# A change to a kernel

A Trainium2 kernel in raw Bass. Each change is traced through the code before it is run; then its result is given, and at the end why.

## The inputs

From the reference program:

~~~python
D_MODEL = 1024
BATCH = 1
SEQ = 512
DEPTH = 2
DEC_BATCH = 8
DEC_SEQ = 8
PAST_LEN = 4096
PAGE_SIZE = 128
N_A_LAYERS = DEPTH // 2
N_B_LAYERS = DEPTH - N_A_LAYERS
D_RNN = D_MODEL
RG_BLOCKS = 8
RG_BLOCK_W = D_RNN // RG_BLOCKS
CONV_W = 4
RG_C = 8.0
HEAD_DIM = 64
N_HEADS = D_MODEL // HEAD_DIM
N_KV_HEADS = 4
GROUP = N_HEADS // N_KV_HEADS
WINDOW = 128
ROPE_THETA = 10000.0
N_KEYS = 128
N_EXPERTS = N_KEYS * N_KEYS
PEER_HEADS = 8
PEER_TOPK = 16
D_KEY = 256
PEER_CHUNK = 128
EPS = 1e-6
kernel_name = 'yoco_rglru_swa_sink_peer_step'
_drawn_inputs = setup_inputs
def setup_inputs(seed: int = 0) -> dict:
    key = jax.random.key(seed)
    ks = jax.random.split(key, 32)
    f32 = jnp.float32
    def nrm(k, shape, scale):
        return jax.random.normal(k, shape, f32) * scale
    def gain(k, shape):
        return 1.0 + 0.02 * jax.random.normal(k, shape, f32)
    na, nb = N_A_LAYERS, N_B_LAYERS
    a0 = jax.random.uniform(ks[10], (na, D_RNN), f32, 0.9, 0.999)
    return {
        'x_prompt': nrm(ks[0], (BATCH, SEQ, D_MODEL), 1.0),
        'x_sample': nrm(ks[1], (DEC_BATCH, DEC_SEQ, D_MODEL), 1.0),
        'state_conv': nrm(ks[2], (na, DEC_BATCH, CONV_W - 1, D_RNN), 1.0),
        'state_h': nrm(ks[3], (na, DEC_BATCH, D_RNN), 0.5),
        'cache_k': nrm(ks[4], (DEC_BATCH, WINDOW, N_KV_HEADS, HEAD_DIM), 1.0),
        'cache_v': nrm(ks[5], (DEC_BATCH, WINDOW, N_KV_HEADS, HEAD_DIM), 1.0),
        'rg_norm': gain(ks[6], (na, D_MODEL)),
        'rg_w_in': nrm(ks[7], (na, D_MODEL, 2 * D_RNN), D_MODEL ** -0.5),
        'rg_conv_w': nrm(ks[8], (na, CONV_W, D_RNN), CONV_W ** -0.5),
        'rg_conv_b': nrm(ks[9], (na, D_RNN), 0.02),
        'rg_wa': nrm(ks[11], (na, RG_BLOCKS, RG_BLOCK_W, RG_BLOCK_W), RG_BLOCK_W ** -0.5),
        'rg_ba': nrm(ks[12], (na, D_RNN), 0.02),
        'rg_wx': nrm(ks[13], (na, RG_BLOCKS, RG_BLOCK_W, RG_BLOCK_W), RG_BLOCK_W ** -0.5),
        'rg_bx': nrm(ks[14], (na, D_RNN), 0.02),
        'rg_lambda': jnp.log(a0) - jnp.log1p(-a0),
        'rg_w_out': nrm(ks[15], (na, D_RNN, D_MODEL), D_RNN ** -0.5),
        'kv_norm': gain(ks[16], (D_MODEL,)),
        'w_kv': nrm(ks[17], (D_MODEL, 2 * N_KV_HEADS * HEAD_DIM), D_MODEL ** -0.5),
        'attn_norm': gain(ks[18], (nb, D_MODEL)),
        'w_q': nrm(ks[19], (nb, D_MODEL, N_HEADS * HEAD_DIM), D_MODEL ** -0.5),
        'sinks': nrm(ks[20], (nb, N_HEADS), 1.0),
        'w_o': nrm(ks[21], (nb, N_HEADS * HEAD_DIM, D_MODEL), (N_HEADS * HEAD_DIM) ** -0.5),
        'ffn_norm': gain(ks[22], (DEPTH, D_MODEL)),
        'peer_wq': nrm(ks[23], (DEPTH, D_MODEL, PEER_HEADS * D_KEY), D_MODEL ** -0.5),
        'peer_subkeys': nrm(ks[24], (DEPTH, 2, N_KEYS, D_KEY // 2), (D_KEY // 2) ** -0.5),
        'peer_u': nrm(ks[25], (DEPTH, N_EXPERTS, D_MODEL), D_MODEL ** -0.5),
        'peer_v': nrm(ks[26], (DEPTH, N_EXPERTS, D_MODEL), 0.1),
        'final_norm': gain(ks[27], (D_MODEL,)),
    }
def setup_inputs(seed=0):
    import zlib
    import numpy as np
    out = dict(_drawn_inputs(seed))
    spreads = {}
    factors = {'rg_ba': 8.0,
     'rg_bx': 7.859,
     'kv_norm': 2.856,
     'attn_norm': 8.0,
     'sinks': 12.006,
     'ffn_norm': 5.47,
     'final_norm': 9.624}
    for name, (base, spread) in spreads.items():
        noise = np.random.default_rng([zlib.crc32(name.encode()), seed]).standard_normal(out[name].shape)
        drawn = base * np.exp(spread * noise) if base else spread * noise
        out[name] = __import__('jax').numpy.asarray(drawn.astype(out[name].dtype))
    for name, factor in factors.items():
        out[name] = (out[name] * factor).astype(out[name].dtype)
    return out
~~~

## The kernel

This version passes the check below. Parts that the changes do not touch are left out, as marked.

~~~python
from contextlib import ExitStack
import concourse.bass as bass
from concourse import mybir
F32 = mybir.dt.float32
F32R = mybir.dt.float32r
U32 = mybir.dt.uint32
ALU = mybir.AluOpType
ACT = mybir.ActivationFunctionType
X = mybir.AxisListType.X
P = 128
D = 1024
NC = D // P
TP, NB, TS = 512, 8, 8
T = TP + NB * TS
H2 = T // 2
TT = -(-T // P)
CW = 4
# ... lines 18 to 20 left out
NQB = TP // WIN
# ... lines 22 to 27 left out
NA = KEYS * DN // TP
SMP = NB * TS
# ... lines 30 to 42 left out
C_N = C_MS + WIN + TS
(N_RG, N_F0, N_KV, N_AT, N_F1, N_FIN) = (NC * i for i in range(6))
P_CW = 6 * NC
P_CB = P_CW + CW * NC
P_BA = P_CB + NC
P_BX = P_BA + NC
P_LAM = P_BX + NC
P_H0 = P_LAM + NC
P_SINK = P_H0 + NC * NB
P_SKS = P_SINK + NH
P_SK = P_SKS + 1
P_N = P_SK + 4 * KEYS
W_IN, W_A, W_X, W_OUT, W_PQ0, W_K, W_Q, W_O, W_PQ1, W_N = 0, 16, 17, 18, 26, 42, 44, 52, 60, 76
D_IN, D_A, D_X, D_OUT, D_PQ0, D_K, D_Q, D_O, D_PQ1, D_N = 0, 16, 24, 32, 40, 56, 58, 66, 74, 90
def tiles_made(w):
    if w < W_A:
        return w + 1
# ... lines 60 to 65 stand in the diff
EXP_S, EXP_T = 12, (22, 34, 54)
TURN_T = (32, 52, 66)
GROUP0, GROUPS_PER_TILE = 53, 1.4
SCR = 4
EARLY, LATE = (0, 1, 3), 2
HOTS = 24
GE = 8
PHID0_AT, PHID1_AT = 64, 4
KEPT = 8
DOTS_UP = 193
def turned_tile(n):
    return (n - KEPT) % KEYS
def groups_of(m):
    lo = min(int(max(0, m - GROUP0) * GROUPS_PER_TILE), DN // 4)
    hi = min(int(max(0, m + 1 - GROUP0) * GROUPS_PER_TILE), DN // 4)
    return range(lo, hi)
def gathers_by(m):
    if m < 7:
        n = 0
    elif m < 9:
        n = 4 * (m - 6)
    elif m < GROUP0:
# ... lines 88 to 102 left out
        self.eng, self.sem, self.n = eng, sem, 0
# ... lines 104 to 108 left out
class Span:
    def __init__(self, nc, at, end):
        self.nc, self.at, self.end = nc, at, end
    def take(self, name, shape, dt=F32):
        size = 4
        for n in shape[1:]:
            size *= n
        t = self.nc.alloc_sbuf_tensor_at(name, shape, dt, offset=self.at, align_bytes=32)
        self.at += -(-size // 32) * 32
        assert self.at <= self.end, (name, self.at, self.end)
        return t
SB_LO, SB_HI = 16512, 229344
def decoder(nc, xin, consts, params, wts, wv, stconv, kcT, kc, vc, uT, u, v,
            yT, convP, hOut, kNew, vNewP, vNewS, kKeep, vKeep, convS, gate_dram, s_dram):
    with ExitStack() as ctx:
        sems = {}
        def sem(name):
            if name not in sems:
                sems[name] = ctx.enter_context(nc.semaphore(name))
            return sems[name]
        ps = ctx.enter_context(nc.psum_tensor("ps", [P, 8, 512], F32))
        base = Span(nc, SB_LO, SB_HI)
        xT = base.take("xT", [P, NC, T])
        cst = base.take("cst", [P, C_COS])
        prm = base.take("prm", [P, P_N])
# ... lines 134 to 139 stand in the diff
        high = base.take("high", [P, 3, NC, P], F32R)
        x_at = base.at
        xh = base.take("xh", [P, NC, T], F32R)
        xl = base.take("xl", [P, NC, T], F32R)
        xn_at = base.at
        xn = base.take("xn", [P, NC, T])
        free_at = base.at
        ident = cst[:, C_ID:C_ID + P]
        iota = cst[:, C_IOTA:C_IOTA + P]
        fold = cst[:, C_FOLD:C_FOLD + SMP]
        st = Span(nc, x_at, xn_at)
        ig = st.take("ig", [P, NC, T])
        dec = st.take("dec", [P, NC, T])
        st = Span(nc, free_at, SB_HI)
        gate = st.take("gate", [P, NC, T])
        xpre = st.take("xpre", [P, NC, TP + CW - 1])
        xpreS = st.take("xpreS", [P, NC, NB, TS + CW - 1])
        xc = st.take("xc", [P, NC, T])
# ... lines 158 to 164 stand in the diff
        vc_sb = st.take("vc_sb", [P, NB, NKV * HD])
        st = Span(nc, free_at, SB_HI)
        atc = st.take("atc", [P, C_N - C_COS])
        qR = st.take("qR", [HD, NH, T])
        kR = st.take("kR", [HD, NKV, T])
        qS = st.take("qS", [HD, NB, NH, TS])
        vtok = st.take("vtok", [P, TT, NKV * HD])
        rot_at = st.at
        rot = st.take("rot", [P, 2, T])
        rc = st.take("rc", [P, 2, T])
        wv_at = st.at
        wv_sb = st.take("wv_sb", [P, NC, NKV * HD])
        st = Span(nc, rot_at, wv_at)
        pss = st.take("pss", [P, NB, WIN + TS])
        pssT = st.take("pssT", [P, NB, P])
        st = Span(nc, wv_at, SB_HI)
        pssN = st.take("pssN", [TS, NB, P])
# ... lines 182 to 184 left out
        st = Span(nc, free_at, SB_HI)
# ... lines 186 to 193 left out
        top_at = st.at
# ... lines 195 to 204 left out
        gblk_at = st.at
        gblk = st.take("gblk", [P, 2, KEYS, GB])
        st = Span(nc, top_at, gblk_at)
        hotA = st.take("hotA", [P, HOTS, KEYS])
        hotB = st.take("hotB", [P, HOTS, KEYS])
        gt = Span(nc, top_at, gblk_at).take("gt", [P, 2, NGB, GE * GB])
        st = Span(nc, gblk_at, SB_HI)
# ... lines 212 to 216 left out
        st = Span(nc, gblk_at, SB_HI)
        hh = st.take("hh", [P, 3, DN], F32R)
        hl = st.take("hl", [P, 3, DN], F32R)
        more_at = st.at
        raw2 = st.take("raw2", [P, 4, NC, P])
        low2 = Span(nc, more_at, SB_HI).take("low2", [P, 4, NC, P], F32R)
        rowsA = Span(nc, xn_at, free_at).take("rowsA", [P, ROWS // 2, D])
        st = Span(nc, x_at, xn_at)
        ytok = st.take("ytok", [P, ND, D])
        accS0 = st.take("accS0", [P, D])
        accS1 = st.take("accS1", [P, D])
        def row_slot(k):
            r = k % ROWS
            return rowsB[:, r] if r < ROWS // 2 else rowsA[:, r - ROWS // 2]
        def tile_raw(m):
            return raw2[:, m % 8] if m >= KEYS and m % 8 < 4 else raw[:, m % 4]
        def tile_low(m):
            return low2[:, m % 8] if m >= KEYS and m % 8 < 4 else low[:, m % 4]
        def halves(lo):
            return ps[:, lo:lo + 2, 0:H2]
        def two(ap):
            return ap.rearrange("p (h t) -> p h t", h=2)
# ... lines 239 to 245 stand in the diff
        s_pairs = s_dram.rearrange("l a p n -> l (a p n)").rearrange("l (g p n) -> l g p n", p=P, n=2 * DN)
        XS0, XS1, YC = 2, 4, (2, 4, 0)
        ACC, SCS, TURN, IOTA = 6, 6, 6, 7
        iotaP = ps[:, IOTA, 0:KEYS]
        keyP = ps[:, IOTA, KEYS:KEYS + 2 * PH * TOPK]
        sbP = ps[:, IOTA, KEYS + 2 * PH * TOPK:]
        block = ctx.enter_context(nc.Block())
        @block.sync
        def _(spq):
            for h in range(2):
                spq.dma_start(xT[:, 4 * h:4 * h + 4], xin[:, 4 * h:4 * h + 4]).then_inc(sem(f"x_loaded{h}"), 16)
# ... lines 257 to 264 stand in the diff
            def experts(l):
                w_end, d_end = (W_K, W_N)[l], (D_K, D_N)[l]
                def load_gates(g):
                    spq.dma_start(gt[:, g % 2], gate_dram[l].rearrange("b p (g n) -> p b g n", n=GE * GB)
                                  [:, :, turned_tile(g * GE) // GE]
                                  ).then_inc(sem(f"gt_loaded{g % 2}"), 16)
                def load_hidden(q):
                    spq.dma_start(sring[:, q % 4].rearrange("p a t -> p (a t)"), s_pairs[l, turned_tile(2 * q) // 2]
                                  ).then_inc(sem(f"s_loaded{q % 4}"), 16)
                def load_v(n):
                    spq.dma_start(tile_raw(KEYS + n), v_tiles[l, turned_tile(n)].rearrange("e (c d) -> e c d", c=NC)
                                  ).then_inc(sem(f"v_loaded{n % 8}"), 16)
                for m in range(KEYS):
                    if m < 2:
                        spq.wait_ge(sem("w_split"), splits_made(w_end - 2 + m))
                    elif m < 4:
                        spq.wait_ge(sem("tile_done"), d_end - 3 + m)
# ... lines 282 to 291 left out
                    spq.wait_ge(sem("mm_done"), after("mm_done", l, KEYS - 3 + q))
                    load_v(q + 4)
                    if q == 0:
                        load_gates(1)
                for n in range(8, KEYS):
                    j = n - 8
                    spq.wait_ge(sem("mm_done"), after("mm_done", l, KEYS + j + 1))
                    load_v(n)
                    if j % 2 == 0:
                        if j < KEPT:
                            spq.wait_ge(sem(f"s_stored{j // 2}"), 16 * (l + 1) * (KEYS - KEPT) // 8)
                        spq.wait_ge(sem("h_split"), after("h_split", l, j + 2))
                        load_hidden(j // 2 + 4)
                    if j % GE == GE - 4 and j // GE + 2 < KEYS // GE:
                        spq.wait_ge(sem("h_mul"), after("h_mul", l, j + 4))
                        load_gates(j // GE + 2)
# ... lines 308 to 321 stand in the diff
            spq.dma_start(wv_sb[:, :, :], wv).then_inc(sem("wv_loaded"), 16)
            load_weights(W_K, W_Q + 2)
            spq.wait_ge(sem("v_ready"), 1)
            spq.dma_start(vNewP, vtok[:, NQB - 1]).then_inc(sem("out_done"), 16)
            spq.dma_start(vNewS, vtok[0:NB * TS, NQB]).then_inc(sem("out_done"), 16)
            spq.wait_ge(sem("k_ready"), 2)
            spq.dma_start(kNew, kR[:, :, TP - WIN:T]).then_inc(sem("out_done"), 16)
            load_weights(W_Q + 2, W_O + 2)
            spq.wait_ge(sem("tile_done"), D_O)
            for b in range(NB):
                spq.dma_start(vnew[:, b], vtok[b * TS:(b + 1) * TS, NQB]).then_inc(sem("vnew_loaded"), 16)
            spq.dma_start(kc_sb[:, :, :, :], kcT).then_inc(sem("kc_loaded"), 16)
            spq.dma_start(vc_sb[:, :, :], vc).then_inc(sem("vc_loaded"), 16)
            load_weights(W_O + 2, W_N)
            experts(1)
            spq.wait_ge(sem("y_ready"), NC)
            spq.dma_start(yT, xn[:, :, :]).then_inc(sem("out_done"), 16)
            spq.wait_ge(sem("states_out"), 48)
            spq.wait_ge(sem("out_done"), 16 * 4)
        @block.gpsimd
        def _(pool):
            pool.memset(ones[:, :], 1.0).then_inc(sem("ones_ready"), 1)
            pool.memset(xpre[:, :, 0:CW - 1], 0.0).then_inc(sem("pad_ready"), 1)
            pool.dma_start(xpreS[:, :, :, 0:CW - 1].rearrange("p c b k -> p (c b) k"), stconv
                           ).then_inc(sem("st_loaded"), 16)
            def split_weights(lo, hi):
# ... lines 348 to 371 stand in the diff
                                       ).then_inc(sem("w_split"), 1)
            def gather(l, k):
                if k == 0:
                    pool.wait_ge(sem("picked"), after("picked", l, 1))
                elif k == S0:
                    pool.wait_ge(sem("picked"), after("picked", l, 2))
                if k == ROWS // 2:
                    pool.wait_ge(sem("xs_done"), after("xs_done", l, 1))
                if k >= ROWS:
                    pool.wait_ge(sem("row_used"), after("row_used", l, k - ROWS + 1))
                c = k % (S0 + S1)
                pool.indirect_dma_start(
                    out=row_slot(k), out_offset=None, in_=u if k < S0 + S1 else v,
                    in_offset=bass.IndirectOffsetOnAxis(ap=pick[:, c:c + 1], axis=0)
                ).then_inc(sem(f"row_loaded{k % ROWS}"), 16)
            def experts(l):
                k = 0
                for m in range(KEYS):
                    pool.wait_ge(sem("hi_ready"), after("hi_ready", l, m + 1))
                    pool.tensor_tensor(low[:, m % 4], raw[:, m % 4], high[:, (m + 2) % 3].bitcast(F32),
                                       ALU.subtract).then_inc(sem("lo_ready"), 1)
# ... lines 393 to 398 left out
            for l, (lo, hi) in enumerate(((0, W_K), (W_K, W_N))):
                split_weights(lo, hi)
                experts(l)
            pool.wait_ge(sem("kept"), 32)
        @block.scalar
        def _(act):
            def square(s):
                if s:
                    act.wait_ge(sem("x_ready"), s)
                    act.wait_ge(sem("tile_done"), (0, D_PQ0, D_K, D_PQ1, D_N)[s])
                for c in range(NC):
                    if not s and c % 4 == 0:
                        act.wait_ge(sem(f"x_loaded{c // 4}"), 16)
                    act.activation(xn[:, c], xT[:, c], ACT.Square).then_inc(sem("sq_ready"), 1)
                if s in (1, 3):
                    high_weight((0, 1)[s // 3], 0)
                    high_weight((0, 1)[s // 3], 1)
                act.wait_ge(sem("ms_ready"), s + 1)
# ... lines 417 to 423 stand in the diff
                for c in range(NC):
                    act.wait_ge(sem("x_whole"), k * NC + c + 1)
                    act.activation(xh[:, c], xn[:, c], ACT.Copy).then_inc(sem("xh_ready"), 1)
            def rg_lru():
                square(0)
                act.activation(sp[:, 0], prm[:, P_LAM:P_LAM + NC], ACT.Exp, scale=-1.0
                               ).then_inc(sem("softplus_step"), 1)
                split_x(X_IN)
                act.wait_ge(sem("softplus_step"), 2)
                act.activation(sp[:, 2], sp[:, 1], ACT.Ln).then_inc(sem("softplus_step"), 1)
                for f in range(NC):
                    act.wait_ge(sem("tile_done"), D_IN + f + 1)
                    act.activation(two(gate[:, f]), halves(dbank(f)), ACT.Gelu_apprx_tanh
                                   ).then_inc(sem("d_free"), 1)
                act.wait_ge(sem("pad_ready"), 1)
                act.wait_ge(sem("st_loaded"), 16)
                for f in range(NC):
                    d = D_IN + NC + f
                    b = dbank(d)
                    act.wait_ge(sem("tile_done"), d + 1)
                    act.activation(xpre[:, f, CW - 1:CW - 1 + H2], ps[:, b, 0:H2], ACT.Copy)
                    act.activation(xpre[:, f, CW - 1 + H2:CW - 1 + TP], ps[:, b + 1, 0:TP - H2], ACT.Copy
                                   ).then_inc(sem("pre_copied"), 1)
                    act.activation(xpreS[:, f, :, CW - 1:],
                                   ps[:, b + 1, TP - H2:H2].rearrange("p (b s) -> p b s", b=NB),
                                   ACT.Copy).then_inc(sem("d_free"), 1)
                for k, (d0, dst, bias) in enumerate(((D_A, rg, P_BA), (D_X, ig, P_BX))):
                    for f in range(NC):
                        act.wait_ge(sem("tile_done"), d0 + f + 1)
                        act.activation(two(dst[:, f]), halves(dbank(d0 + f)), ACT.Sigmoid,
                                       bias=prm[:, bias + f:bias + f + 1]).then_inc(sem("d_free"), 1)
                act.wait_ge(sem("d_free"), D_OUT)
# ... lines 456 to 466 left out
                split_x(X_OUT)
            def queries(l):
                d0 = (D_PQ0, D_PQ1)[l]
# ... lines 470 to 476 left out
                for f in range(2 * PH):
                    act.wait_ge(sem("tile_done"), d0 + f + 1)
# ... lines 479 to 485 left out
                    act.activation(two(qT[:, f % 6]), halves(dbank(d0 + f)), ACT.Copy).then_inc(sem("d_free"), 1)
# ... lines 487 to 490 left out
            def high_tile(l, m):
# ... lines 492 to 497 left out
                elif m:
                    act.wait_ge(sem("tile_done"), (D_K, D_N)[l] - 2 + m)
                act.activation(high[:, (m + 2) % 3], tile_raw(m), ACT.Copy).then_inc(sem("hi_ready"), 1)
# ... lines 501 to 579 left out
            def rope_shift(first_tile, n):
                for f in range(n):
                    d = first_tile + f
                    act.wait_ge(sem("tile_done"), d + 1)
                    if d - D_K >= 2:
                        act.wait_ge(sem("roped"), d - D_K - 1)
                    for q in range(4):
                        src = 32 * (q ^ 1)
                        ins = act.activation(two(rot[32 * q:32 * q + 32, d % 2]),
                                             ps[src:src + 32, dbank(d):dbank(d) + 2, 0:H2], ACT.Copy)
                    ins.then_inc(sem("rot_ready"), 1)
            def attention():
# ... lines 592 to 595 left out
                act.activation(vtok[0:NB * TS, 4], ps[0:NB * TS, 6, 0:NKV * HD], ACT.Copy
                               ).then_inc(sem("v_ready"), 1)
                act.wait_ge(sem("tile_done"), D_Q)
# ... lines 599 to 622 left out
                act.activation(pssN[:, :, :].rearrange("p (b j) k -> p b (j k)", b=2), ps[0:TS, 6:8, :],
# ... lines 624 to 638 left out
        def _(dve):
# ... lines 640 to 647 left out
            def low_half(k, c):
                dve.wait_ge(sem("xh_ready"), k * NC + c + 1)
                dve.tensor_tensor(xl[:, c], xn[:, c], xh[:, c].bitcast(F32), ALU.subtract
                                  ).then_inc(sem("xl_ready"), 1)
# ... lines 652 to 659 left out
            def add_residual(d0):
                for f in range(NC):
                    dve.wait_ge(sem("tile_done"), d0 + f + 1)
                    dve.tensor_tensor(two(xT[:, f]), two(xT[:, f]), halves(dbank(d0 + f)), ALU.add
                                      ).then_inc(sem("d_free"), 1)
            def rg_lru():
# ... lines 666 to 684 left out
                for f in range(NC):
                    dve.wait_ge(sem("pre_copied"), f + 1)
                    dve.wait_ge(sem("d_free"), D_IN + NC + f + 1)
                    outs = (xc[:, f, 0:TP], xc[:, f, TP:T].rearrange("p (b s) -> p b s", b=NB))
                    def tap(k):
                        return (xpre[:, f, k:k + TP], xpreS[:, f, :, k:k + TS])
                    for k in range(CW):
                        w = prm[:, P_CW + k * NC + f:P_CW + k * NC + f + 1]
                        for o, i in zip(outs, tap(k)):
# ... lines 694 to 698 left out
                            if k < CW - 1:
                                chain.did(ins)
                        if k < CW - 1:
                            chain.settle()
                    ins.then_inc(sem("xc_ready"), 1)
                for f in range(NC):
                    dve.wait_ge(sem("d_free"), D_X + f + 1)
# ... lines 706 to 710 left out
                starts = dec[:, :, TP:T].rearrange("p c (b s) -> p c b s", b=NB)[:, :, :, 0]
                bstarts = ig[:, :, TP:T].rearrange("p c (b s) -> p c b s", b=NB)[:, :, :, 0]
# ... lines 713 to 722 left out
                for f in range(NC + lag):
                    if f < NC:
                        dve.wait_ge(sem("mult_ready"), f + 1)
                        chain.did(dve.tensor_tensor(ig[:, f], ig[:, f], rg[:, f], ALU.mult))
                    if f >= lag:
                        low_half(X_OUT, f - lag)
                    if f < NC:
                        chain.settle()
                        chain.did(dve.tensor_tensor(bstarts[:, f], bstarts[:, f], ah0[:, f], ALU.add))
                        chain.settle()
                        dve.tensor_tensor_scan(rg[:, f], dec[:, f], ig[:, f], 0.0, ALU.mult, ALU.add
                                               ).then_inc(sem("scanned"), 1)
                dve.wait_ge(sem("scanned"), NC)
                chain.did(dve.tensor_copy(hlast[:, :, 0:1], rg[:, :, TP - 1:TP]))
                dve.tensor_copy(hlast[:, :, 1:1 + NB],
                                rg[:, :, TP:T].rearrange("p c (b s) -> p c b s", b=NB)[:, :, :, TS - 1]
# ... lines 739 to 745 stand in the diff
                dve.wait_ge(sem("sc_copied"), after("sc_copied", l, j + 1))
                for i, t in enumerate(EARLY):
                    chain.did(dve.max(sv[:, t, j, 0:8], b[:, i]))
                chain.settle()
                for i, t in enumerate(EARLY):
                    chain.did(dve.max_index(si[:, t, j, 0:8], sv[:, t, j, 0:8], b[:, i]))
                    chain.did(dve.match_replace(sc2[:, i], sv[:, t, j, 0:8], b[:, i], BIG))
                chain.settle()
                dve.memset(mark[:, :], 0.0).then_inc(sem("sc_read"), 1)
                for i, t in enumerate(EARLY):
                    chain.did(dve.max(sv[:, t, j, 8:16], sc2[:, i]))
                chain.settle()
                for i, t in enumerate(EARLY):
                    chain.did(dve.max_index(si[:, t, j, 8:16], sv[:, t, j, 8:16], sc2[:, i]))
            def stage1_late(js):
# ... lines 761 to 764 left out
                for i, j in enumerate(js):
# ... lines 766 to 768 left out
                for i, j in enumerate(js):
                    chain.did(dve.max(sv[:, LATE, j, 8:16], sc2[:, i]))
                chain.settle()
                for i, j in enumerate(js):
                    chain.did(dve.max_index(si[:, LATE, j, 8:16], sv[:, LATE, j, 8:16], sc2[:, i]))
                chain.settle()
            def stage1_samples(l, q):
                def scores(a):
                    return ps[:, SCS, a * KEYS:(a + 1) * KEYS]
                best, at = svS[:, 2 * q:2 * q + 2], siS[:, 2 * q:2 * q + 2]
# ... lines 779 to 782 left out
                for a in range(2):
                    chain.did(dve.max_index(at[:, a, 0:8], best[:, a, 0:8], scores(a)))
# ... lines 785 to 790 left out
                for a in range(2):
                    chain.did(dve.max_index(at[:, a, 8:16], best[:, a, 8:16], scS2[:, a]))
                chain.settle()
            def experts(l):
                rows_done = 0
                def dots(n):
                    nonlocal rows_done
                    for k in range(rows_done, min(rows_done + n, GATH)):
# ... lines 799 to 816 left out
                        elif c in (0, S0):
# ... lines 818 to 826 left out
                def best_pairs(svt, sit, nh, g, ex, ia, ib, free=None, between=None):
# ... lines 828 to 833 left out
                    at = 0
                    for i, n, w in PAIR_ROWS:
                        chain.did(dve.tensor_tensor(
                            c[:, :, at:at + n * w].rearrange("p h (i j) -> p h i j", j=w),
                            s4[:, :, 0, i:i + n].unsqueeze(3).broadcast_to([P, nh, n, w]),
                            sb[:, :, 0:w].unsqueeze(2).broadcast_to([P, nh, n, w]), ALU.add))
                        at += n * w
# ... lines 841 to 861 left out
                    dve.tensor_tensor(ex, cv[:, 0:nh], cv[:, 0:nh, 0:1].broadcast_to([P, nh, TOPK]),
                                      ALU.subtract).then_inc(sem("ex_in"), 1)
# ... lines 864 to 891 left out
                    chain.did(dve.tensor_tensor(j_, q_, t_, ALU.subtract))
# ... lines 893 to 934 left out
                def one_hots(t):
                    dve.wait_ge(sem("slot_ready"), after("slot_ready", l, t + 1))
                    for g in range(t * P // 4, (t + 1) * P // 4):
# ... lines 938 to 940 left out
                        for a, hot in enumerate((hotA, hotB)):
# ... lines 942 to 957 left out
                def low_hidden(n):
                    dve.wait_ge(sem("hh_ready"), after("hh_ready", l, n + 1))
                    dve.tensor_tensor(hl[:, n % 3], sring[:, n // 2 % 4, n % 2], hh[:, n % 3].bitcast(F32),
                                      ALU.subtract).then_inc(sem("h_split"), 1)
                if l == 0:
                    dve.wait_ge(sem("consts_loaded"), 16)
                def low_tile(m):
                    dve.wait_ge(sem("hi_ready"), after("hi_ready", l, m + 1))
                    dve.tensor_tensor(tile_low(m), tile_raw(m), high[:, (m + 2) % 3].bitcast(F32), ALU.subtract
# ... lines 967 to 1016 left out
                for k in range(NC):
                    dve.wait_ge(sem("y_turned"), after("y_turned", l, k + 1))
                    dve.tensor_tensor(xT[:, k, 0:TP], xT[:, k, 0:TP], ps[:, (2, 3, 0, 1)[k % 4], :], ALU.add
                                      ).then_inc(sem("y_added"), 1)
                dve.wait_ge(sem("fold_done"), l + 1)
                dve.tensor_tensor(xT[:, :, TP:T], xT[:, :, TP:T], ps[:, ACC, :].rearrange("p (c t) -> p c t", c=NC),
# ... lines 1023 to 1025 left out
            def rope(d0, n, dst):
                for f in range(n):
# ... lines 1028 to 1031 left out
                    dve.tensor_tensor(two(rc[:, r]), halves(dbank(d)), two(atc[:, 0:T]), ALU.mult
                                      ).then_inc(sem("d_free"), 1)
                    chain.settle()
                    dve.wait_ge(sem("d_free"), d + 1)
# ... lines 1036 to 1038 left out
            def attention():
# ... lines 1040 to 1044 left out
                dve.wait_ge(sem("tile_done"), D_Q)
# ... lines 1046 to 1050 left out
                dve.tensor_copy(qS[:, :, :, :], qR[:, :, TP:T].rearrange("p h (b s) -> p b h s", b=NB)
                                ).then_inc(sem("qS_ready"), 1)
                ob = xn
                dve.wait_ge(sem("tile_done"), D_O)
                U = NQB * NKV
                def scale_max(u):
# ... lines 1057 to 1077 left out
                    dve.tensor_tensor(m[:, 3, 0:GRP], sk, m[:, 0, 0:GRP], ALU.subtract
# ... lines 1079 to 1098 left out
                def sample_max():
                    dve.wait_ge(sem("s_scores"), 1)
                    for h in range(2):
                        chain.did(dve.scalar_tensor_tensor(
                            pss[:, 4 * h:4 * h + 4],
                            sbank(h).rearrange("p b (j k) -> p (b j) k", j=2)[:, :, 0:WIN + TS], HD ** -0.5,
                            atc[:, C_MS - C_COS:C_MS - C_COS + WIN + TS].unsqueeze(1).broadcast_to([P, NB // 2, WIN + TS]),
# ... lines 1106 to 1113 left out
                    dve.tensor_tensor(pss[:, :, :], pss[:, :, :],
                                      sm[:, 0, 0].unsqueeze(2).broadcast_to([P, NB, WIN + TS]), ALU.subtract
# ... lines 1116 to 1134 left out
                dve.tensor_tensor(pss[:, :, :], pss[:, :, :],
                                  sm[:, 0, 5].unsqueeze(2).broadcast_to([P, NB, WIN + TS]), ALU.mult
                                  ).then_inc(sem("s_ready"), 1)
                dve.wait_ge(sem("s_out"), 1)
                for g in range(GRP):
                    e = g % 2
                    for bb in range(2):
                        ins = dve.tensor_copy(
                            ob[e * HD:(e + 1) * HD, :, TP:T].rearrange("p (k c) (b s) -> p c b k s", k=NKV, b=NB)
# ... lines 1144 to 1153 left out
                dve.wait_ge(sem("d_free"), D_PQ1)
                dve.memset(mark[:, :], 0.0).then_inc(sem("x_ready"), 1)
            rg_lru()
            for l, (s, off) in enumerate(((1, N_F0), (3, N_F1))):
# ... lines 1158 to 1160 left out
                norm_apply(off, (X_F0, X_F1)[l])
                experts(l)
            norm_stats(4)
            norm_apply(N_FIN, None)
        @block.tensor
        def _(pe):
            def sum_squares(s):
                if s == 0:
                    pe.wait_ge(sem("ones_ready"), 1)
                for c in range(NC):
                    pe.wait_ge(sem("sq_ready"), NC * s + c + 1)
                    for h in range(2):
                        ins = pe.matmul(ps[:, 4 + h, 0:H2], ones[:, :], xn[:, c, h * H2:(h + 1) * H2],
                                        start=(c == 0), stop=(c == NC - 1))
                ins.then_inc(sem("sum_done"), 1)
# ... lines 1176 to 1182 stand in the diff
                        pe.wait_ge(sem("xl_ready"), k * NC + c + 1)
                    for j, (a, x) in enumerate(((high[:, i], xh), (high[:, i], xl), (low[:, 2 + i], xh))):
                        for h in range(2):
                            ins = pe.matmul(ps[:, 2 * i + h, 0:H2], a[:, c], x[:, c, h * H2:(h + 1) * H2],
                                            start=(c == 0 and j == 0), stop=(c == NC - 1 and j == 2))
                ins.then_inc(sem("tile_done"), 1)
# ... lines 1189 to 1194 stand in the diff
                    for f in range(NC):
                        d = d0 + f
                        pe.wait_ge(sem("xc_ready"), f + 1)
                        pe.wait_ge(sem("d_free"), d - 1)
                        for h in range(2):
                            ins = pe.matmul(ps[:, dbank(d) + h, 0:H2], raw[:, w % 2, f],
                                            xc[:, f, h * H2:(h + 1) * H2], start=True, stop=True)
                        ins.then_inc(sem("tile_done"), 1)
            def experts(l):
                w0, d0 = (W_PQ0, W_PQ1)[l], (D_PQ0, D_PQ1)[l]
                def scores(j):
                    pe.wait_ge(sem("d_free"), d0 + j + 1)
                    if j >= 2:
                        pe.wait_ge(sem("sc_copied"), after("sc_copied", l, j - 1))
                    sk = prm[:, P_SK + (2 * l + j % 2) * KEYS:P_SK + (2 * l + j % 2 + 1) * KEYS]
                    for i, t in enumerate((*EARLY, LATE)):
# ... lines 1211 to 1213 left out
                def sample_scores(q):
                    if q:
                        pe.wait_ge(sem("scS_read"), after("scS_read", l, q))
                    for j in range(4 * q, 4 * q + 4):
                        e, a = j // 2 % 2, j % 2
                        sk = prm[:, P_SK + (2 * l + a) * KEYS:P_SK + (2 * l + a + 1) * KEYS]
                        ins = pe.matmul(ps[e * SMP:(e + 1) * SMP, SCS, a * KEYS:(a + 1) * KEYS],
                                        qT[:, j % 6, TP:T], sk, start=True, stop=True)
                    ins.then_inc(sem("ss_done"), 1)
                def up(m):
# ... lines 1224 to 1226 left out
                    a, b = high[:, (m + 2) % 3], low[:, m % 4]
                    for c in range(NC):
                        for k, (w, x) in enumerate(((a, xh), (a, xl), (b, xh))):
# ... lines 1230 to 1232 left out
                def sparse_x():
                    for e in range(2):
                        for c in range(NC):
                            pe.matmul(ps[e * SMP:(e + 1) * SMP, XS0 + c // 4, (c % 4) * P:(c % 4 + 1) * P],
                                      xn[:, c, TP:T], ident, start=True, stop=True)
                    pe.wait_ge(sem("sc_copied"), after("sc_copied", l, 2 * PH))
                    for c in range(NC):
                        ins = pe.matmul(ps[:, XS1 + c // 4, (c % 4) * P:(c % 4 + 1) * P],
                                        xn[:, c, DN:TP], ident, start=True, stop=True)
# ... lines 1242 to 1260 left out
                def down(n):
# ... lines 1262 to 1264 left out
                    vh = high[:, (m + 2) % 3].rearrange("p c d -> p (c d)")
                    vl = tile_low(m).rearrange("p c d -> p (c d)")
                    for c in (0, 2, 1):
                        if n == 0:
                            if c == 0:
                                pe.wait_ge(sem("g_copied"), after("g_copied", l, DN // 4))
                            elif c == 2:
# ... lines 1272 to 1274 left out
                        for i, (h, w) in enumerate(((hh, vh), (hh, vl), (hl, vh))):
# ... lines 1276 to 1297 left out
                for f in range(2 * PH):
                    project_tile(w0, d0, f, (X_F0, X_F1)[l])
# ... lines 1300 to 1317 left out
            def attention():
                project(W_K, D_K, 2, X_KV)
# ... lines 1320 to 1326 left out
                project(W_Q, D_Q, NC, X_AT)
# ... lines 1328 to 1361 left out
                def sample_scores():
# ... lines 1363 to 1367 left out
                    for b in range(NB):
                        for kv in range(NKV):
                            o = sbank(b // 4)[32 * kv:32 * kv + 32, b // 2 % 2, (b % 2) * 256:(b % 2) * 256 + WIN + TS]
                            q = qS[:, b, kv * GRP:(kv + 1) * GRP].rearrange("p g s -> p (g s)")
                            pe.matmul(o[:, 0:WIN], q, kc_sb[:, b, kv], start=True, stop=True)
                            ins = pe.matmul(o[:, WIN:], q, kR[:, kv, TP + b * TS:TP + (b + 1) * TS],
# ... lines 1374 to 1386 left out
                pe.wait_ge(sem("s_ready"), 1)
                pe.wait_ge(sem("o_copied"), NQB * NKV)
                for b in range(NB):
                    pe.transpose(ps[:, 4 + b // 4, (b % 4) * P:(b % 4 + 1) * P], pss[:, b, 0:WIN], ident)
                    ins = pe.transpose(ps[0:TS, 6 + b // 4, (b % 4) * P:(b % 4 + 1) * P], pss[:, b, WIN:], ident)
                ins.then_inc(sem("sturn"), 1)
                pe.wait_ge(sem("pssT_ready"), 1)
                for b in range(NB):
                    for kv in range(NKV):
                        o = ps[0:HD, b // 4, (b % 4) * P + 32 * kv:(b % 4) * P + 32 * kv + 32]
                        pe.matmul(o, vc_sb[:, b, kv * HD:(kv + 1) * HD], pssT[:, b, 32 * kv:32 * kv + 32],
                                  start=True, stop=False)
                        ins = pe.matmul(o, vnew[:, b, kv * HD:(kv + 1) * HD], pssN[:, b, 32 * kv:32 * kv + 32],
                                        start=False, stop=True)
                ins.then_inc(sem("s_out"), 1)
                project(W_O, D_O, NC, X_O)
# ... lines 1403 to 1409 stand in the diff
                    attention()
                sum_squares((1, 3)[l])
                experts(l)
            sum_squares(4)
def _shape_constants():
    import numpy as np
    c = np.zeros((P, C_N), np.float32)
    c[:, C_ID:C_ID + P] = np.eye(P)
    c[:, C_IOTA:C_IOTA + P] = np.arange(P)
    half = HD // 2
    inv = np.float32(10000.0) ** (-np.arange(half, dtype=np.float32) / np.float32(half))
    pos = np.concatenate([np.arange(TP), np.tile(4096 + np.arange(TS), NB)]).astype(np.float32)
    ang = (inv[:, None] * pos[None, :]).astype(np.float32).astype(np.float64)
    cos, sin = np.cos(ang), np.sin(ang)
    c[:, C_COS:C_COS + T] = np.tile(cos, (4, 1))
    c[:, C_SIN:C_SIN + T] = np.concatenate([-sin, sin, -sin, sin])
# ... lines 1426 to 1429 left out
    s = q % TS
    c[:, C_MS:C_MS + WIN] = np.where(k > s, 0, BIG)
    c[:, C_MS + WIN:C_MS + WIN + TS] = np.where(np.arange(TS)[None, :] <= s, 0, BIG)
    c[:, C_FOLD:C_FOLD + SMP] = np.tile(np.eye(SMP), (2, 1))
    return c
def kernel(**inputs):
# ... lines 1436 to 1444 left out
    xin = np.concatenate([a["x_prompt"].reshape(TP, D), a["x_sample"].reshape(NB * TS, D)])
# ... lines 1446 to 1451 left out
    params = np.concatenate([
        chunks(gains), chunks(a["rg_conv_w"].ravel()), chunks(a["rg_conv_b"].ravel()),
        chunks(a["rg_ba"].ravel()), chunks(a["rg_bx"].ravel()), chunks(a["rg_lambda"].ravel()), h0,
        np.broadcast_to(sinks, (P, NH)), np.repeat(sinks, TS).reshape(P, 1), subkeys], axis=1)
    w_kv = a["w_kv"]
    wts = np.concatenate([
# ... lines 1458 to 1460 left out
    arrays = {
        "xin": xin, "consts": _shape_constants(), "params": params, "wts": wts,
        "wv": w_kv[:, NKV * HD:].reshape(NC, P, NKV * HD).transpose(1, 0, 2),
        "stconv": a["state_conv"][0].reshape(NB, CW - 1, NC, P).transpose(3, 2, 0, 1).reshape(P, NC * NB, CW - 1),
# ... lines 1465 to 1472 left out
    outs = {
        "yT": (P, NC, T), "convP": (P, NC, CW - 1), "hOut": (P, NC, 1 + NB), "kNew": (HD, NKV, WIN + NB * TS),
        "vNewP": (P, NKV * HD), "vNewS": (NB * TS, NKV * HD), "kKeep": (NB, WIN - TS, NKV * HD),
        "vKeep": (NB, WIN - TS, NKV * HD), "convS": (P, NC * NB, CW - 1),
# ... lines 1477 to 1483 left out
    args.append(nc.dram_tensor("s_dram", (2, NA, P, TP), f32, kind="Internal").ap())
# ... lines 1485 to 1487 left out
    convP = r["convP"].transpose(2, 1, 0).reshape(1, 1, CW - 1, D)
    convS = r["convS"].reshape(P, NC, NB, CW - 1).transpose(2, 3, 1, 0).reshape(1, NB, CW - 1, D)
    h = r["hOut"].transpose(2, 1, 0).reshape(1 + NB, D)
    kn = r["kNew"].transpose(2, 1, 0)
    ks = np.concatenate([r["kKeep"].reshape(NB, WIN - TS, NKV, HD), kn[WIN:].reshape(NB, TS, NKV, HD)], axis=1)
    vs = np.concatenate([r["vKeep"].reshape(NB, WIN - TS, NKV, HD), r["vNewS"].reshape(NB, TS, NKV, HD)], axis=1)
    return (y[:TP].reshape(1, TP, D), y[TP:].reshape(NB, TS, D), convP, h[:1].reshape(1, 1, D),
            kn[:WIN].reshape(1, WIN, NKV, HD), r["vNewP"].reshape(1, WIN, NKV, HD), convS,
            h[1:].reshape(1, NB, D), ks, vs)
~~~

## The check

Each version is built for the chip and then run in the instruction-level simulator with its race detector on. The run must end, and the outputs must be finite and agree with the reference within bounds. A version can fail by a data race, a semaphore race, a deadlock, NaN or inf, wrong values, a read of memory that it has not written, or a refusal by the build. The simulator fills memory that was never written with NaN and refuses most reads of bytes that still belong to an earlier tile.

## Change 1, to the kernel above

~~~diff
--- before.py
+++ after.py
@@ -60,6 +60,9 @@
     if w in (W_A, W_X):
         return D_A + NC * (w - W_A + 1)
     return w + 1 + 2 * (NC - 1)
+OUTS = 4
+def loads_made(w):
+    return (w if w < W_OUT else w - OUTS) // 2 + 1
 def splits_made(w):
     return w + 1 if w < W_A else w - 1
 (X_IN, X_OUT, X_F0, X_KV, X_AT, X_O, X_F1) = range(7)
@@ -134,6 +137,9 @@
         rinv = base.take("rinv", [P, T])
         ones = base.take("ones", [P, P])
         mark = base.take("mark", [P, 1])
+        keepP = base.take("keepP", [P, NC, CW - 1])
+        keepS = base.take("keepS", [P, NC, NB, CW - 1])
+        hlast = base.take("hlast", [P, NC, 1 + NB])
         raw_at = base.at
         raw = base.take("raw", [P, 4, NC, P])
         low = Span(nc, raw_at, SB_HI).take("low", [P, 4, NC, P], F32R)
@@ -158,7 +164,10 @@
         rg = st.take("rg", [P, NC, T])
         sp = st.take("sp", [P, 4, NC])
         ah0 = st.take("ah0", [P, NC, NB])
-        hlast = st.take("hlast", [P, NC, 1 + NB])
+        out_at = st.at
+        outR = st.take("outR", [P, OUTS, NC, P])
+        outL = Span(nc, out_at, SB_HI).take("outL", [P, OUTS, NC, P], F32R)
+        outH = st.take("outH", [P, 2, NC, P], F32R)
         st = Span(nc, x_at, xn_at)
         vnew = st.take("vnew", [TS, NB, NKV * HD])
         kc_sb = st.take("kc_sb", [HD, NB, NKV, WIN])
@@ -239,7 +248,9 @@
         def sbank(u):
             return ps[:, 4 * (u % 2):4 * (u % 2) + 2, :]
         def dbank(d):
-            return 2 * (d % 2)
+            return 2 * (d - D_OUT) if D_OUT <= d < D_OUT + OUTS else 2 * (d % 2)
+        def out_high(f):
+            return (outH[:, 0], outH[:, 1], high[:, 1], high[:, 2])[f]
         def wide(b):
             return ps[:, b:b + 2, :].rearrange("p b n -> p (b n)")
         v_tiles = v.rearrange("(l a b) d -> l a b d", l=2, b=KEYS)
@@ -257,8 +268,11 @@
             spq.dma_start(prm[:, :], params).then_inc(sem("params_loaded"), 16)
             def load_weights(lo, hi):
                 for w in range(lo, hi):
-                    if w - 2 in (W_A, W_X):
-                        spq.wait_ge(sem("tile_done"), tiles_made(w - 2))
+                    if W_OUT <= w < W_OUT + OUTS:
+                        spq.dma_start(outR[:, w - W_OUT], wts[w]).then_inc(sem("out_loaded"), 16)
+                        continue
+                    if w - 2 - OUTS in (W_A, W_X):
+                        spq.wait_ge(sem("tile_done"), tiles_made(w - 2 - OUTS))
                     elif w >= 2:
                         spq.wait_ge(sem("w_split"), splits_made(w - 2))
                     spq.dma_start(raw[:, w % 2], wts[w]).then_inc(sem(f"w_loaded{w % 2}"), 16)
@@ -308,14 +322,13 @@
             load_weights(0, 3)
             spq.dma_start(cst[:, :], consts[:, 0:C_COS]).then_inc(sem("consts_loaded"), 16)
             load_weights(3, W_PQ0)
-            spq.wait_ge(sem("pre_copied"), NC)
-            spq.wait_ge(sem("d_free"), D_A)
-            spq.dma_start(convP, xpre[:, :, TP:TP + CW - 1]).then_inc(sem("states_out"), 16)
-            spq.dma_start(convS, xpreS[:, :, :, TS:TS + CW - 1].rearrange("p c b k -> p (c b) k")
+            load_weights(W_PQ0, W_K)
+            spq.wait_ge(sem("state_kept"), 1)
+            spq.dma_start(convP, keepP[:, :, :]).then_inc(sem("states_out"), 16)
+            spq.dma_start(convS, keepS[:, :, :, :].rearrange("p c b k -> p (c b) k")
                           ).then_inc(sem("states_out"), 16)
             spq.wait_ge(sem("hlast_ready"), 1)
             spq.dma_start(hOut, hlast[:, :, :]).then_inc(sem("states_out"), 16)
-            load_weights(W_PQ0, W_K)
             experts(0)
             spq.wait_ge(sem("x_ready"), 2)
             spq.dma_start(atc[:, :], consts[:, C_COS:C_N]).then_inc(sem("atc_loaded"), 16)
@@ -348,24 +361,42 @@
                 for w in range(lo, hi):
                     if w in (W_A, W_X):
                         continue
-                    if w == W_OUT:
+                    if w == W_PQ0 + 4:
                         pool.dma_start(kKeep, kc[:, TS:WIN]).then_inc(sem("kept"), 16)
                         pool.dma_start(vKeep, vc.rearrange("p b n -> b p n")[:, TS:WIN]).then_inc(sem("kept"), 16)
-                    if w == W_OUT + 2:
+                    if w == W_OUT:
+                        pool.wait_ge(sem("out_loaded"), 16 * OUTS)
+                        pool.wait_ge(sem("tile_done"), D_A)
+                    if W_OUT <= w < W_OUT + OUTS:
+                        f = w - W_OUT
+                        pool.tensor_copy(out_high(f), outR[:, f]).then_inc(sem("wh_ready"), 1)
+                        pool.wait_ge(sem("wh_ready"), splits_made(w))
+                        pool.tensor_tensor(outL[:, f], outR[:, f], out_high(f).bitcast(F32), ALU.subtract
+                                           ).then_inc(sem("w_split"), 1)
+                        continue
+                    if w == W_OUT + OUTS:
+                        pool.wait_ge(sem("pre_copied"), NC)
+                        pool.wait_ge(sem("d_free"), D_A)
+                        pool.tensor_copy(keepP[:, :, :], xpre[:, :, TP:TP + CW - 1])
+                        pool.tensor_copy(keepS[:, :, :, :], xpreS[:, :, :, TS:TS + CW - 1]
+                                         ).then_inc(sem("state_kept"), 1)
+                    if w == W_OUT + OUTS + 1:
                         for f in range(NC):
                             pool.wait_ge(sem("scanned"), f + 1)
                             pool.tensor_tensor(xn[:, f], rg[:, f], gate[:, f], ALU.mult
                                                ).then_inc(sem("x_whole"), 1)
                     n = splits_made(w) - 1
                     wl = low[:, 2 + w % 2]
-                    pool.wait_ge(sem(f"w_loaded{w % 2}"), 16 * (w // 2 + 1))
+                    pool.wait_ge(sem(f"w_loaded{w % 2}"), 16 * loads_made(w))
                     if W_PQ0 <= w < W_K or w >= W_PQ1:
                         pool.wait_ge(sem("qh_ready"), w + 1 - (W_PQ0 if w < W_K else W_PQ1 - 2 * PH))
                         pool.tensor_tensor(wl, raw[:, w % 2], high[:, w % 2].bitcast(F32), ALU.subtract
                                            ).then_inc(sem("w_split"), 1)
                         continue
-                    if n >= 2:
-                        pool.wait_ge(sem("tile_done"), tiles_made(w - 2 if w - 2 not in (W_A, W_X) else w - 4))
+                    if w == W_OUT + OUTS + 1:
+                        pool.wait_ge(sem("tile_done"), D_OUT + OUTS)
+                    elif n >= 2 and w != W_OUT + OUTS:
+                        pool.wait_ge(sem("tile_done"), tiles_made(w - 2))
                     pool.tensor_copy(high[:, w % 2], raw[:, w % 2]).then_inc(sem("wh_ready"), 1)
                     pool.wait_ge(sem("wh_ready"), n + 1 - (2 * PH if w >= W_K else 0))
                     pool.tensor_tensor(wl, raw[:, w % 2], high[:, w % 2].bitcast(F32), ALU.subtract
@@ -417,7 +448,7 @@
                 act.activation(rinv[:, :], rinv[:, :], ACT.Sqrt).then_inc(sem("rms_ready"), 1)
             def high_weight(l, f):
                 w = (W_PQ0, W_PQ1)[l] + f
-                act.wait_ge(sem(f"w_loaded{w % 2}"), 16 * (w // 2 + 1))
+                act.wait_ge(sem(f"w_loaded{w % 2}"), 16 * loads_made(w))
                 act.wait_ge(sem("tile_done"), tiles_made(w - 2))
                 act.activation(high[:, w % 2], raw[:, w % 2], ACT.Copy).then_inc(sem("qh_ready"), 1)
             def split_x(k):
@@ -739,7 +770,6 @@
                                 ).then_inc(sem("hlast_ready"), 1)
                 add_residual(D_OUT)
                 dve.wait_ge(sem("d_free"), D_PQ0)
-                dve.wait_ge(sem("states_out"), 48)
                 dve.memset(mark[:, :], 0.0).then_inc(sem("x_ready"), 1)
             def stage1(l, j):
                 b = sc[:, j % SCR]
@@ -1176,7 +1206,9 @@
             def project_tile(w0, d0, f, k):
                 i, w, d = f % 2, w0 + f, d0 + f
                 pe.wait_ge(sem("w_split"), splits_made(w))
-                if d >= 2:
+                if D_OUT + OUTS <= d < D_PQ0:
+                    pe.wait_ge(sem("d_free"), d - OUTS + 1)
+                elif d >= 2:
                     pe.wait_ge(sem("d_free"), d - 1)
                 for c in range(NC):
                     if f == 0:
@@ -1189,6 +1221,22 @@
             def project(w0, d0, n, k):
                 for f in range(n):
                     project_tile(w0, d0, f, k)
+            def outputs():
+                pe.wait_ge(sem("d_free"), D_OUT)
+                pe.wait_ge(sem("w_split"), splits_made(W_OUT + OUTS - 1))
+                for c in range(NC):
+                    pe.wait_ge(sem("xl_ready"), X_OUT * NC + c + 1)
+                    for f in range(OUTS):
+                        a, b = out_high(f), outL[:, f]
+                        for j, (w, x) in enumerate(((a, xh), (a, xl), (b, xh))):
+                            for h in range(2):
+                                ins = pe.matmul(ps[:, dbank(D_OUT + f) + h, 0:H2], w[:, c],
+                                                x[:, c, h * H2:(h + 1) * H2],
+                                                start=(c == 0 and j == 0), stop=(c == NC - 1 and j == 2))
+                        if c == NC - 1:
+                            ins.then_inc(sem("tile_done"), 1)
+                for f in range(OUTS, NC):
+                    project_tile(W_OUT, D_OUT, f, X_OUT)
             def rg_gates():
                 for w, d0 in ((W_A, D_A), (W_X, D_X)):
                     pe.wait_ge(sem(f"w_loaded{w % 2}"), 16 * (w // 2 + 1))
@@ -1403,7 +1451,7 @@
             sum_squares(0)
             project(W_IN, D_IN, 2 * NC, X_IN)
             rg_gates()
-            project(W_OUT, D_OUT, NC, X_OUT)
+            outputs()
             for l in range(2):
                 if l == 1:
                     sum_squares(2)
~~~

### Trace

**Step 1. The hunks in order.**
- `loads_made` and `OUTS = 4`: count `w_loaded` without the four tiles w=18..21.
- `keepP`, `keepS`, `hlast`: in `base`, 96 + 768 + 288 = 1152 bytes per partition.
- `outR`/`outL` (one address) and `outH`: after `ah0`, 16384 + 8192 bytes.
- `dbank`: d=32..35 map to banks 0, 2, 4, 6. `out_high` mixes `outH` with `high[:, 1]` and `high[:, 2]`.
- `load_weights`: w=18..21 go to `outR` on `out_loaded`; the W_A/W_X waits move to w=22, 23.
- State DMAs read `keepP`/`keepS` and come after the PQ0 loads.
- Pool: new splits, state copies, moved `kept` DMAs and `xn` product, new `tile_done` waits.
- ACT `high_weight`: uses `loads_made`.
- DVE: `states_out` wait removed.
- PE: new `d_free` wait in `project_tile`, and `outputs()` replaces the projection.

**Step 2. Load counts.** Loads on `w_loaded0` are w=0,2,..,16 (nine), then 22. `loads_made(22)` = 18//2+1 = 10, and `loads_made(23)` = 19//2+1 = 10. Both match. At w=22 the wait is `tiles_made(16)` = 24, after the W_A matmuls; at w=23 it is 32. At w=24 it is `splits_made(22)` = 21, the 21st split (16 + 4 + 1). PE's own gate wait for w=16 asks 16·9 and is met by w=16. The printed counts close. `out_loaded` is awaited only at its full 64, which the Trainium skill's DMA page makes a safe meaning for several DMAs on one semaphore.

**Step 3. Is `high[:, 1]` or `high[:, 2]` overwritten while read?** Pool waits `tile_done >= D_A` = 16 before w=18, so w=14 and w=15 are consumed. w=22 writes `high[:, 0]` and `low[:, 2]`, last used by w=14; this is why no new wait is needed. w=23 writes `high[:, 1]`, which is `out_high(2)`; it first waits `tile_done >= 36`, after d=35. w=24 waits `tiles_made(22)` = 37 and w=25 waits 38. `wh_ready` is 17..20 for the outputs and 21 for w=22, agreeing with `n + 1`. These rewrites are ordered.

**Step 4. `outL` over `outR`.** `pool.tensor_tensor(outL[:, f], outR[:, f], ...)` writes element by element over its own input at the same address, after `wh_ready` shows that the copy has read it. Every `outR` byte is loaded before the wait on 64. Inputs and output are in SBUF, legal for GpSimd. Closed.

**Step 5. Space.** From 16512, the printed base tiles with about 1280 bytes of `cst` (its size is partly left out) reach roughly 127040 at `free_at`. Recurrent tiles to `ah0` add 18432 + 16480 + 2816 + 18432 + 18432 + 128 + 256 = 74976. With 24576 more the end is 226592, under 229344 by 2752. The exact `C_COS` and the experts' layout are left out, so this is not a proof, but nothing printed exceeds the limit.

**Step 6. Can the moved work deadlock?** Pool at w=22 needs load 22, which needs `tile_done` 24, which needs W_A and `xc_ready`; no part needs Pool's later work. At w=23 it runs all eight `x_whole` products before waiting for tile 36. PE's `outputs()` needs `w_split >= 20` and `xl_ready`, both available by then. `load_weights(W_PQ0, W_K)` no longer waits behind state DMAs, and DVE no longer waits on `states_out`, so postponing those DMAs does not hold `x_ready`. No cycle appears.

**Step 7. State copies.** Pool waits `pre_copied >= 8` and `d_free >= 16`, thus all `xpre` and `xpreS` writes. The `keepP` copy has no increment; the next copy increments `state_kept`. The skill's GPSIMD page has each core finish its share of one instruction before the next, and the second completes only when all cores are done, so its count covers both. `hlast` is awaited through `hlast_ready`. Removing the `states_out` wait is covered, since the DMA sources are now base tiles that no printed later line rewrites.

**Step 8. Banks at the start of `outputs()`.** `d_free >= 32` frees the gate banks. Banks 4 and 5 held the first norm's sums, read before `xh` and hence before all projections. d=32 fills 0–1, d=33 2–3, d=34 4–5, d=35 6–7. A group opens with `start` only at c=0, j=0, and each has its own banks, so no group clears another's bits. DVE reads each through `dbank` after the matching `tile_done`. These four hold.

**Step 9. Banks for d=36..39.** `project_tile` writes `ps[:, 2 * i + h, 0:H2]` with i = f % 2. The wait is now `pe.wait_ge(sem("d_free"), d - OUTS + 1)`:
- d=36 (f=4), banks 0–1: wait 33. The 33rd increment is the residual add of d=32, which read banks 0–1. Right.
- d=37 (f=5), banks 2–3: wait 34, the add of d=33. Right.
- d=38 (f=6), banks 0–1: wait 35, the add of d=34, which read banks 4–5. The last user of banks 0–1 is now d=36, whose add makes `d_free` 37.
- d=39 (f=7), banks 2–3: wait 36, though d=37's add makes it 38.

**Step 10. Does another wait supply 37 for d=38?** The tile also waits `w_split >= splits_made(24)` = 23. Pool's split of w=24 waits `tile_done >= 37`, which says PE finished d=36, not that DVE read it. Load 24 waits only on `w_split`. The `xl_ready` wait stands under `if f == 0`. DVE's add of d=36 waits for the same `tile_done` 37 and then reads `halves(dbank(36))`, banks 0–1. From tile 37 onward that read and PE's writes of d=38 are on two engines with no semaphore between. The old wait `d - 1` would have asked 37.

PE runs the 48 matmuls of d=37 between, so DVE often finishes in time; that is timing, not order. The Trainium skill's PSUM page names a TensorE write against a VectorE read of one bank and quadrant as a collision that hardware does not arbitrate.

**Step 11. After the finding.** d=40 takes the `elif` branch with `d_free >= 39`, covering d=38's banks; d=41 waits 40. `sum_squares(1)` follows `x_ready`, after all adds. The moved `kept` DMAs are DRAM copies with the final wait unchanged.

**Step 12. Weighing.** The missing order in step 9 holds on every schedule as an absent edge, and the race detector compares accesses by such edges. Wrong values would need the overlap to occur in time and come second. The remaining uncertainty is the partly unseen space total. The forecast is a data race on PSUM banks 0–1 between the matmuls of d=38 and the residual add of d=36, and likewise on banks 2–3 for d=39 against d=37.

Verdict before the run: it fails with a data race (chance of passing: 6 in 100).

### Result

The version failed with a data race.

~~~text
PsumBankConflict: PSUM bank conflict (core 0): PE WRITE(ps) and the earlier DVE READ(ps) both use PSUM bank 0, partitions 0-31, and nothing orders them: the earlier instruction is DVE instruction #155 and engine PE is only synchronized with DVE instructions through #153.
Prior Instruction I-11262 : DVE TensorTensor wait:S[tile_done]>=37 out=[dt.float32@xT_49_set+2304:[[4608, 128], [1, 576]]] in=[dt.float32@xT_49_set+2304:[[4608, 128], [1, 576]], dt.float32@ps_set:[[4096, 128], [512, 2], [1, 288]]] op=AluOpType.add  update:S[d_free]++1
Current Instruction I-19351 :  PE Matmult wait:S[d_free]>=35 out=[dt.float32@ps_set:[[4096, 128], [1, 288]]] in=[dt.float32r@xh_61_set:[[4608, 128], [1, 288]], dt.float32r@high_60_set:[[3072, 128], [1, 128]]] start_tensor_calc=True stop_tensor_calc=False tile_size=(128, 128) tile_position=(0, 0) 
~~~

## Trying a fix

Steps 9 and 10 found it: PE's wait S[d_free]>=35 is d=38, whose write to bank 0 meets DVE #155, the add that waited tile_done>=37 (d=36); PE knows only #153, d=34. Tiles 38 and 39 must wait for 37 and 38, while 36 and 37 keep theirs.

~~~diff
--- before.py
+++ after.py
@@ -1207,5 +1207,5 @@
                 i, w, d = f % 2, w0 + f, d0 + f
                 pe.wait_ge(sem("w_split"), splits_made(w))
-                if D_OUT + OUTS <= d < D_PQ0:
+                if D_OUT + OUTS <= d < D_OUT + OUTS + 2:
                     pe.wait_ge(sem("d_free"), d - OUTS + 1)
                 elif d >= 2:
~~~

Tiles 38 and 39 now fall to the branch `d - 1`, so `d_free` must reach 37 and 38, the adds of d=36 and d=37. Those adds need only `tile_done` 37 and 38, which PE has already issued, so no cycle arises. No space changes. What remains is a fault hidden so far: the order of the state copies before their DMAs, or an experts' tile over the new recurrent tiles in left-out lines. Passing is likely. Chance of passing: 86 in 100.

The patched version passed the check.

The pass confirms that waits of 37 and 38 order PE's writes of d=38 and d=39 after the adds of d=36 and d=37; the patched version was not run on a chip. The patch cures the fault and gives up no hunk: tiles 36 and 37 keep the new wait, and tiles 38 and 39 wait for the last readers of their banks and no further. Another place to mend, untested, is `dbank` together with `project_tile`, moving d=38 and d=39 to banks 4 to 7. No run tested the other hunks alone.

## Why change 1 failed

The deciding rule is in the Trainium skill's PSUM page: a TensorE write and a VectorE read of one bank and quadrant must be ordered, since hardware does not arbitrate. Before the change `dbank` alternated two pairs for every tile and PE waited for `d - 1`, which counts the read of tile d−2, the last user of the pair. A chip would be harmed when the two overlap; not run.

The trace in hindsight. Step 9 decided it, by recounting the last user of each bank pair; step 10 closed off the other waits. Both hold. The d=39 pair, waiting 36 where 38 is due, was not reported, but the repair changes it too. The failing version reached simulation, so step 5's doubt about the space total is settled; that doubt rested on the left-out size of `cst` and the left-out experts' layout. The patched version keeps the other hunks, so what steps 3, 4, 6 and 7 examined holds nothing that the check objects to.

To carry over. When a change spreads a few tiles over more PSUM banks and relaxes the bank-free wait, recount for every later tile which tile last used its banks, and see that some wait orders that tile's reader before the new write. Here tiles 36 to 39 go back to two pairs of banks, so the shorter wait holds only for the first reuse of each pair.
